# A change to a kernel

A Trainium2 kernel in Tile. Each change is traced through the code before it is run; then its result is given, and at the end why.

## The inputs

From the reference program:

~~~python
D_MODEL = 1024
BATCH = 1
SEQ = 1024
DEPTH = 1
DEC_BATCH = 1
DEC_SEQ = 64
PAST_LEN = 512
CHUNK = 64
N_META = 16
HEAD_DIM = 64
D_ATT = D_MODEL // 2
D_CONV = D_MODEL - D_ATT
N_HEADS = D_ATT // HEAD_DIM
N_KV = 2
GROUP = N_HEADS // N_KV
KV_DIM = N_KV * HEAD_DIM
WINDOW = 128
BAND_CHUNKS = -(-WINDOW // CHUNK) + 1
CONV_W = 31
RMS_EPS = 1e-6
LN_EPS = 1e-5
ATTN_SCALE = HEAD_DIM ** -0.5
SPLIT_IDX = [D_ATT, D_ATT + KV_DIM, D_ATT + 2 * KV_DIM, 2 * D_ATT + 2 * KV_DIM,
             2 * D_ATT + 2 * KV_DIM + 2 * D_CONV]
D_IN = 2 * D_ATT + 2 * KV_DIM + 3 * D_CONV
kernel_name = "hymba_swa_sink_conformer_conv_stream_step"
_drawn_inputs = setup_inputs
def setup_inputs(seed: int = 0) -> dict:
    key = jax.random.key(seed)
    ks = jax.random.split(key, 18)
    rows = min(WINDOW, PAST_LEN)
    f32 = jnp.float32
    nrm = lambda k, shp: jax.random.normal(k, shp, f32)
    return {
        "x_prompt": nrm(ks[0], (BATCH, SEQ, D_MODEL)),
        "x_sample": nrm(ks[1], (DEC_BATCH, DEC_SEQ, D_MODEL)),
        "cache_k": nrm(ks[2], (DEPTH, DEC_BATCH, rows, N_KV, HEAD_DIM)),
        "cache_v": nrm(ks[3], (DEPTH, DEC_BATCH, rows, N_KV, HEAD_DIM)),
        "state_conv": 0.5 * nrm(ks[4], (DEPTH, DEC_BATCH, CONV_W - 1, D_CONV)),
        "meta_tokens": nrm(ks[5], (N_META, D_MODEL)),
        "g_pre": 1.0 + 0.05 * nrm(ks[6], (DEPTH, D_MODEL)),
        "w_in": nrm(ks[7], (DEPTH, D_MODEL, D_IN)) * D_MODEL ** -0.5,
        "sinks": 0.5 * nrm(ks[8], (DEPTH, N_HEADS)),
        "g_att": 1.0 + 0.05 * nrm(ks[9], (DEPTH, D_ATT)),
        "conv_w": nrm(ks[10], (DEPTH, CONV_W, D_CONV)) * CONV_W ** -0.5,
        "ln_g": 1.0 + 0.05 * nrm(ks[11], (DEPTH, D_CONV)),
        "ln_b": 0.02 * nrm(ks[12], (DEPTH, D_CONV)),
        "w_pw": nrm(ks[13], (DEPTH, D_CONV, D_CONV)) * D_CONV ** -0.5,
        "g_conv": 1.0 + 0.05 * nrm(ks[14], (DEPTH, D_CONV)),
        "w_out": nrm(ks[15], (DEPTH, D_ATT + D_CONV, D_MODEL)) * (D_ATT + D_CONV) ** -0.5,
        "g_post": 1.0 + 0.05 * nrm(ks[16], (DEPTH, D_MODEL)),
    }
def setup_inputs(seed=0):
    import zlib
    import numpy as np
    out = dict(_drawn_inputs(seed))
    spreads = {}
    factors = {'sinks': 8.0, 'ln_b': 5.586}
    for name, (base, spread) in spreads.items():
        noise = np.random.default_rng([zlib.crc32(name.encode()), seed]).standard_normal(out[name].shape)
        drawn = base * np.exp(spread * noise) if base else spread * noise
        out[name] = __import__('jax').numpy.asarray(drawn.astype(out[name].dtype))
    for name, factor in factors.items():
        out[name] = (out[name] * factor).astype(out[name].dtype)
    return out
~~~

## The kernel

This version passes the check below. Lines that stand in the diff are not repeated here, as marked.

~~~python
from contextlib import ExitStack, contextmanager
import numpy as np
import concourse.bass as bass
import concourse.tile as tile
from concourse import mybir
from concourse.masks import make_identity
from concourse._compat import with_exitstack
F32 = mybir.dt.float32
F32R = mybir.dt.float32r
AF = mybir.ActivationFunctionType
ALU = mybir.AluOpType
P = 128
D = 1024
SEQ = 1024
DEC = 64
META = 16
NTOK = SEQ + DEC + META
NQ = SEQ + DEC
KT = D // P
HD = 64
NH = 8
W = 31
LEFT = W - 1
UW = LEFT + SEQ + LEFT + DEC
HW = UW - LEFT
SOFF = SEQ + LEFT
CH = ((0, 384), (384, 768), (768, NTOK))
LNC = ((0, 280), (280, 560), (560, 840), (840, HW))
NCHUNK = SEQ // HD
NKEY = 192 + META + 1
RMS_EPS = 1e-6
LN_EPS = 1e-5
QT, AT, BT, GAT, GBT = 0, 4, 8, 12, 16
KM, VM = 20, 21
@with_exitstack
def layer_kernel(ctx: ExitStack, tc: tile.TileContext, x, w_in, w_pw, w_out, vec, g_post,
                 bias_in, cache_kT, cache_k, cache_v, stateT,
                 y_p, y_s, nk_p, nv_p, nc_p, nk_s, nv_s, nc_s):
    nc = tc.nc
    @contextmanager
    def prio(p):
        old = tc.cur_priority
# ... lines 43 to 48 stand in the diff
    m4 = ctx.enter_context(tc.tile_pool(name="m4", bufs=2))
    sm = ctx.enter_context(tc.tile_pool(name="sm", bufs=2))
    psum = ctx.enter_context(tc.tile_pool(name="psum", bufs=1, space=bass.MemoryType.PSUM))
    def ps_tile(tag, bufs, name):
        return psum.tile([P, 512], F32, tag=tag, bufs=bufs, name=name)
    def chunks(ap):
        return ap.rearrange("p (c q) -> p c q", q=HD)
    def mm_ps(name):
# ... lines 57 to 62 stand in the diff
    nc.vector.memset(ones_m, 1.0 / 512.0)
    mhalf = const.tile([P, 1], F32, name="mhalf")
    nc.vector.memset(mhalf, -0.5)
    eps_ln = const.tile([P, 1], F32, name="eps_ln")
    nc.vector.memset(eps_ln, LN_EPS)
    warm = const.tile([P, 1], F32, name="warm")
    nc.scalar.activation(warm, mhalf, AF.Sigmoid)
    vt = const.tile([P, 28 + 4 * W], F32, name="vec_t")
    bias = const.tile([P, 4, NKEY], F32, name="bias")
    kw = [const.tile([P, NKEY], F32, name=f"kw{i}") for i in range(3)]
    vB = [const.tile([P, P], F32, name=f"vB{i}") for i in range(2)]
    vcache = const.tile([P, P], F32, name="vcache")
    kTb = const.tile([P, NTOK], F32, name="kTb")
    vTb = const.tile([P, NTOK], F32, name="vTb")
    qb = const.tile([P, NCHUNK + 1, 4, HD], F32, name="qb")
    H = const.tile([P, 4, HW], F32, name="H")
    sqc = const.tile([P, HW], F32, name="sqc")
    ra = const.tile([P, 9], F32, name="ra")
    rc = const.tile([P, 9], F32, name="rc")
    g_pre = vt[:, 0:8]
    g_ac = vt[:, 8:16]
    ln_g = vt[:, 16:20]
    ln_b = vt[:, 20:24]
    snk = vt[:, 24:28]
    def conv_w(i, j):
        return vt[:, 28 + i * W + j:29 + i * W + j]
    def load_w(src, name):
        raw = wp.tile([P, KT, P], F32, tag="wraw", bufs=2, name=f"wraw{name}")
        nc.sync.dma_start(raw, src.rearrange("p (k c) -> p k c", k=KT))
        hi = wp.tile([P, KT, P], F32R, tag="whi", name=f"whi{name}")
        lo = wp.tile([P, KT, P], F32R, tag="wlo", name=f"wlo{name}")
        nc.scalar.activation(hi, raw, AF.Copy)
        nc.gpsimd.tensor_tensor(out=lo, in0=raw, in1=hi.bitcast(F32), op=ALU.subtract)
        return hi, lo
    def load_in(mi):
        return load_w(w_in[mi], f"{mi}")
    def xrows(T):
        return P if T < 8 else NTOK - 8 * P
    xT = []
    xis = {}
    def load_x(T):
        r = xrows(T)
        xi = slot(("T", "P", "B")[T % 3], f"x{T}", (P, D))
        nc.sync.dma_start(xi[:r], x[T * P:T * P + r])
        xis[T] = xi
    def rstd_of(dst, ss, r, n):
        nc.vector.tensor_scalar(out=ss[:r, 0:1], in0=ss[:r, 0:1], scalar1=1.0 / n, scalar2=RMS_EPS,
                                op0=ALU.mult, op1=ALU.add)
        nc.gpsimd.tensor_tensor(out=dst[:r], in0=ss[:r, 0:1], in1=mhalf[:r], op=ALU.pow)
# ... lines 112 to 158 stand in the diff
            s, e = max(c0, a), min(c1, b)
            if s < e:
# ... lines 161 to 185 stand in the diff
        nc.sync.dma_start(nc_s[:, i * P:(i + 1) * P], so[:LEFT, P:2 * P])
    def conv(i):
        u = us[i]
        h = H[:, i, :]
        nc.vector.tensor_scalar(out=h, in0=u[:, 0:HW], scalar1=conv_w(i, 0), scalar2=None,
                                op0=ALU.mult)
# ... lines 192 to 217 stand in the diff
            nc.scalar.activation(H[:, i, a:b], H[:, i, a:b], AF.Silu, scale=ln_g[:, i:i + 1],
                                 bias=ln_b[:, i:i + 1])
    def pointwise(n, wpw):
        a, b = LNC[n]
        w = b - a
        hc = H[:, :, a:b]
        zh = slot("T", f"zh{n}", (P, 4, 280), F32R)
        zl = slot("P", f"zl{n}", (P, 4, 280), F32R)
        nc.scalar.activation(zh[:, :, :w], hc, AF.Copy)
        nc.vector.tensor_tensor(out=zl[:, :, :w], in0=hc, in1=zh[:, :, :w].bitcast(F32),
                                op=ALU.subtract)
        for m in range(4):
            hi, lo = wpw[m // 2]
            off = 4 * (m % 2)
# ... lines 232 to 238 stand in the diff
                if m == 0:
                    nc.scalar.activation(sqc[:, a:b], ps[:, :w], AF.Square)
                else:
                    t = sm.tile([P, 384], F32, tag="gate", bufs=4, name=f"csq{n}_{m}")
                    nc.scalar.activation(t[:, :w], ps[:, :w], AF.Square)
# ... lines 244 to 256 stand in the diff
        t0 = c * HD
        if sample:
            kt = kw[2]
            nc.gpsimd.tensor_copy(kt[:, P:192], kTb[:, SEQ:NQ])
# ... lines 261 to 283 stand in the diff
            for g in range(2):
                i = 2 * g + j
                nc.vector.tensor_tensor_reduce(
                    out=T[:, i, lo:], in0=sps[g][:, j * 256 + lo:j * 256 + NKEY],
                    in1=bias[:, i, lo:], scale=-0.125, scalar=3.0e38, op0=ALU.add, op1=ALU.min,
                    accum_out=st[:, i:i + 1])
                nc.scalar.activation(T[:, i, lo:], T[:, i, lo:], AF.Exp, scale=-1.0,
                                     bias=st[:, i:i + 1], accum_out=st[:, 4 + i:5 + i])
        nc.vector.reciprocal(st[:, 8:12], st[:, 4:8])
# ... lines 293 to 318 stand in the diff
        if Tt not in asq:
            asq[Tt] = sm.tile([P, 4, P], F32, tag="asq", bufs=2, name=f"asq{Tt}")
        o = (c % 2) * HD
        nc.scalar.activation(asq[Tt][:, :, o:o + HD], av4, AF.Square)
        if c % 2 or sample:
            w = HD if sample else P
# ... lines 325 to 368 stand in the diff
                                scalar2=None, op0=ALU.mult)
    nc.scalar.dma_start(kw[2][:, 0:P], cache_kT)
# ... lines 371 to 390 stand in the diff
    nc.sync.dma_start(nk_p, so[:, 0:P])
# ... lines 392 to 428 stand in the diff
    wo = {}
    order = [4, 5, 6, 7, 0, 1, 2, 3]
    for pz in range(3):
        ks = order[3 * pz:3 * pz + 3]
        bt = bigp.tile([P, len(ks), 2, D], F32R, tag=f"big{pz}", name=f"wo{pz}")
        for i, k in enumerate(ks):
            raw = wp.tile([P, KT * P], F32, tag="wraw", bufs=2, name=f"woraw{k}")
            nc.sync.dma_start(raw, w_out[k])
            hi = bt[:, i, 0, :]
            lo = bt[:, i, 1, :]
            nc.scalar.activation(hi, raw, AF.Copy, scale=g_ac[:, k:k + 1])
            nc.vector.scalar_tensor_tensor(out=lo, in0=raw, scalar=g_ac[:, k:k + 1],
                                           in1=hi.bitcast(F32), op0=ALU.mult, op1=ALU.subtract)
            wo[k] = (hi, lo)
    gp = slot("B", "gpost", (P, D))
    nc.sync.dma_start(gp, g_post.broadcast_to([P, D]))
    for T in range(9):
        r = P if T < 8 else HD
        t0 = T * P
        h0 = T * P if T < 8 else SOFF
# ... lines 449 to 455 stand in the diff
            d = mh[:, 4 * half:4 * half + 4, :r]
            dl = ml[:, 4 * half:4 * half + 4, :r]
            if half:
                src = H[:, :, h0:h0 + r]
            else:
                src = qb[:, 2 * T:2 * T + r // HD].rearrange("p c t q -> p t c q")
                d = d.rearrange("p t (c q) -> p t c q", q=HD)
                dl = dl.rearrange("p t (c q) -> p t c q", q=HD)
            nc.scalar.activation(d, src, AF.Copy)
            nc.vector.tensor_tensor(out=dl, in0=src, in1=d.bitcast(F32), op=ALU.subtract)
        xi = slot("T", f"xr{T}", (P, D))
        nc.sync.dma_start(xi[:r], x[t0:t0 + r])
        y = slot("B", f"y{T}", (P, D))
        ss = sm.tile([P, 3], F32, tag="yss", bufs=3, name=f"yss{T}")
        for j in range(2):
            for half in (1, 0):
                ps = mm_ps(f"y{T}_{j}_{half}")
# ... lines 473 to 480 stand in the diff
                        nc.scalar.activation(ys, ps[:r, :], AF.Copy, scale=rc[:r, T:T + 1])
                    else:
                        nc.vector.scalar_tensor_tensor(out=ys, in0=ps[:r, :], scalar=ra[:r, T:T + 1],
                                                       in1=ys, op0=ALU.mult, op1=ALU.add)
            nc.scalar.activation(vTb[:r, j * 512:(j + 1) * 512], ys, AF.Square, accum_out=ss[:r, j:j + 1])
            nc.vector.tensor_tensor(out=ys, in0=ys, in1=gp[:r, j * 512:(j + 1) * 512], op=ALU.mult)
        rstd_y(ss, r)
        o = slot("P", f"o{T}", (P, D))
        for j in range(2):
            js = slice(j * 512, (j + 1) * 512)
            nc.vector.scalar_tensor_tensor(out=o[:r, js], in0=y[:r, js], scalar=ss[:r, 2:3], in1=xi[:r, js],
                                           op0=ALU.mult, op1=ALU.add)
            dst = y_p[t0:t0 + r] if T < 8 else y_s
            nc.sync.dma_start(dst[:, js], o[:r, js])
_OUTS = [(1024, 1024), (64, 1024), (128, 128), (128, 128), (30, 512),
         (128, 128), (128, 128), (30, 512)]
_SHAPES = [(1, 1024, 1024), (1, 64, 1024), (1, 1, 128, 2, 64), (1, 1, 128, 2, 64),
           (1, 1, 30, 512), (1, 1, 128, 2, 64), (1, 1, 128, 2, 64), (1, 1, 30, 512)]
def _head_cols(base):
    return [np.r_[base + 64 * t:base + 64 * t + 64, base + 64 * (t + 4):base + 64 * (t + 4) + 64]
            for t in range(4)]
def _plain_cols(base, n):
    return [np.arange(base + 128 * i, base + 128 * (i + 1)) for i in range(n)]
def _layout(inputs):
    f = {k: np.asarray(v) for k, v in inputs.items()}
    x = np.concatenate([f["x_prompt"][0], f["x_sample"][0], f["meta_tokens"]], axis=0)
    w = f["w_in"][0].reshape(8, 128, -1)
    cols = (_head_cols(0) + _plain_cols(1280, 4) + _plain_cols(1792, 4) + _head_cols(768)
            + _plain_cols(2304, 4) + _plain_cols(512, 2))
    w_in = np.stack([w[:, :, c].transpose(1, 0, 2).reshape(128, 1024) for c in cols])
    hrow = np.concatenate(_head_cols(0))
    orow = np.concatenate([hrow, np.arange(512, 1024)])
    w_out = f["w_out"][0][orow].reshape(8, 128, 1024)
    pw = f["w_pw"][0].reshape(4, 128, 2, 2, 128)
    w_pw = pw.transpose(2, 1, 3, 0, 4).reshape(2, 128, 1024)
    fm = lambda a: a.reshape(-1, 128).T
    sinks = f["sinks"][0].reshape(4, 2)
    vec = np.concatenate([
        fm(f["g_pre"][0]), fm(f["g_att"][0][hrow]), fm(f["g_conv"][0]), fm(f["ln_g"][0]),
        fm(f["ln_b"][0]), np.repeat(sinks.T, 64, axis=0),
        f["conv_w"][0].reshape(31, 4, 128).transpose(2, 1, 0).reshape(128, 124)], axis=1)
    bias = np.zeros((2, 64, 4, NKEY), np.float32)
    dist = np.abs(np.arange(64)[:, None] + 128 - np.arange(192)[None, :]).astype(np.float32)
    for i in range(4):
        for h2 in range(2):
            bias[h2, :, i, :192] = -8.0 * 2.0 ** -(2 * i + h2 + 1) * dist
    st = f["state_conv"][0, 0].reshape(30, 4, 128).transpose(2, 1, 0)
    ck = f["cache_k"][0, 0].reshape(128, 128)
    cv = f["cache_v"][0, 0].reshape(128, 128)
    return [x, w_in, w_pw, w_out, vec, f["g_post"].reshape(1, 1024),
            bias.reshape(128, 4, NKEY), ck.T, ck, cv, st]
_IN_NAMES = ["x", "w_in", "w_pw", "w_out", "vec", "g_post", "bias", "cache_kT", "cache_k",
             "cache_v", "stateT"]
def kernel(**inputs):
    import concourse.bacc as _bacc
    from concourse.bass_utils import run_bass_kernel_spmd as _run
    nc = _bacc.Bacc("TRN2", target_bir_lowering=False, num_devices=1)
    arrays, args = {}, []
    for name, a in zip(_IN_NAMES, _layout(inputs)):
        a = np.ascontiguousarray(a)
        arrays[f"in_{name}_dram"] = a
        args.append(nc.dram_tensor(f"in_{name}_dram", a.shape, mybir.dt.from_np(a.dtype),
                                   kind="ExternalInput").ap())
    for i, shape in enumerate(_OUTS):
        args.append(nc.dram_tensor(f"out_{i}_dram", shape, F32, kind="ExternalOutput").ap())
    with tile.TileContext(nc) as tc:
        layer_kernel(tc, *args)
    r = _run(nc, [arrays], core_ids=[0])
    return tuple(np.asarray(r.results[0][f"out_{i}_dram"]).reshape(s) for i, s in enumerate(_SHAPES))
~~~

## The check

Each version is built for the chip and then run in the instruction-level simulator with its race detector on. The run must end, and the outputs must be finite and agree with the reference within bounds. A version can fail by a data race, a semaphore race, a deadlock, NaN or inf, wrong values, a read of memory that it has not written, or a refusal by the build. The simulator fills memory that was never written with NaN and refuses most reads of bytes that still belong to an earlier tile. Tile gives a tile its slot at its first write; tiles of one tag take their slots in the order in which the code first writes them, while other ready work may be reordered; a deadlock over slots is found when the kernel is built.

## Change 1, to the kernel above

~~~diff
--- before.py
+++ after.py
@@ -43,6 +43,10 @@
         tc.cur_priority = p
         yield
         tc.cur_priority = old
+    def mm(*a, **k):
+        return tc.keep_in_program_order(nc.tensor.matmul(*a, **k))
+    def tp(*a, **k):
+        return tc.keep_in_program_order(nc.tensor.transpose(*a, **k))
     const = ctx.enter_context(tc.tile_pool(name="const", bufs=1))
     bigp = ctx.enter_context(tc.tile_pool(name="bigp", bufs=1))
     wp = ctx.enter_context(tc.tile_pool(name="wp", bufs=2))
@@ -57,6 +61,8 @@
         return ps_tile("mm", 3, name)
     def slot(tag, name, shape=(P, 1152), dt=F32):
         return m4.tile(list(shape), dt, tag=tag, bufs=4 if tag == "B" else 2, name=name)
+    URG = -100000
+    CONV = 500000
     ident = const.tile([P, P], F32, name="ident")
     make_identity(nc, ident)
     ones_m = const.tile([P, P], F32, name="ones_m")
@@ -112,47 +118,60 @@
     def rstd_y(ss, r):
         nc.vector.tensor_tensor(out=ss[:r, 0:1], in0=ss[:r, 0:1], in1=ss[:r, 1:2], op=ALU.add)
         rstd_of(ss[:, 2:3], ss, r, D)
-    def prep_chunk(n):
+    def prep_stats(n):
         c0, c1 = CH[n]
-        xt = bigp.tile([P, KT, 2, c1 - c0], F32R, tag=f"big{n}", name=f"xT{n}")
-        xT.append(xt)
-        xns = []
+        xT.append(bigp.tile([P, KT, 2, c1 - c0], F32R, tag=f"big{n}", name=f"xT{n}"))
         for T in range(3 * n, 3 * n + 3):
             r = xrows(T)
             xi = xis[T]
             ss = sm.tile([P, 2], F32, tag="ss", bufs=3, name=f"ss{T}")
-            if T % 3 == 1:
-                nc.vector.tensor_tensor_reduce(out=kTb[:r, :D], in0=xi[:r], in1=xi[:r],
-                                               scale=1.0, scalar=0.0, op0=ALU.mult, op1=ALU.add,
-                                               accum_out=ss[:r, 0:1])
-            else:
-                nc.scalar.activation(vTb[:r, :D], xi[:r], AF.Square, accum_out=ss[:r, 0:1])
+            nc.scalar.activation(vTb[:r, :D], xi[:r], AF.Square, accum_out=ss[:r, 0:1])
             rstd_of(ss[:, 1:2], ss, r, D)
             nc.vector.tensor_scalar(out=xi[:r], in0=xi[:r], scalar1=ss[:r, 1:2], scalar2=None,
                                     op0=ALU.mult)
-            xns.append((xi, r))
-        w = c1 - c0
-        for k in range(KT):
-            ps = ps_tile("s" if k % 2 else "pt", 2, f"xps{n}_{k}")
-            for i, (xn, r) in enumerate(xns):
-                nc.tensor.transpose(ps[:, i * P:i * P + r], xn[:r, k * P:(k + 1) * P], ident[:r, :r])
-            nc.scalar.activation(xt[:, k, 0, :w], ps[:, :w], AF.Copy, scale=g_pre[:, k:k + 1])
-            nc.vector.scalar_tensor_tensor(out=xt[:, k, 1, :w], in0=ps[:, :w],
-                                           scalar=g_pre[:, k:k + 1],
-                                           in1=xt[:, k, 0, :w].bitcast(F32),
-                                           op0=ALU.mult, op1=ALU.subtract)
-    def gemm(mi, n, w):
-        hi, lo = w
+    def xps(n, k):
+        w = CH[n][1] - CH[n][0]
+        xt = xT[n]
+        ps = ps_tile("s" if k % 2 else "pt", 2, f"xps{n}_{k}")
+        for i, T in enumerate(range(3 * n, 3 * n + 3)):
+            r = xrows(T)
+            tp(ps[:, i * P:i * P + r], xis[T][:r, k * P:(k + 1) * P], ident[:r, :r])
+        nc.scalar.activation(xt[:, k, 0, :], ps[:, :w], AF.Copy, scale=g_pre[:, k:k + 1])
+        nc.vector.scalar_tensor_tensor(out=xt[:, k, 1, :], in0=ps[:, :w],
+                                       scalar=g_pre[:, k:k + 1], in1=xt[:, k, 0, :].bitcast(F32),
+                                       op0=ALU.mult, op1=ALU.subtract)
+    def unit(mi, n, w, done):
         c0, c1 = CH[n]
         if mi not in (KM, VM) and not (AT <= mi < GAT):
             c1 = min(c1, NQ)
         wd = c1 - c0
-        ps = mm_ps(f"g{mi}_{n}")
-        for k in range(KT):
-            for s, (lw, part) in enumerate(((hi, 0), (hi, 1), (lo, 0))):
-                nc.tensor.matmul(ps[:, :wd], lhsT=lw[:, k, :], rhs=xT[n][:, k, part, :wd],
-                                 start=(k == 0 and s == 0), stop=(k == KT - 1 and s == 2))
-        return ps, c0, c1
+        box = []
+        def step(k, s):
+            def go():
+                hi, lo = w()
+                if not box:
+                    box.append(mm_ps(f"g{mi}_{n}"))
+                lw, part = ((hi, 0), (hi, 1), (lo, 0))[s]
+                mm(box[0][:, :wd], lhsT=lw[:, k, :], rhs=xT[n][:, k, part, :wd],
+                   start=(k == 0 and s == 0), stop=(k == KT - 1 and s == 2))
+                if k == KT - 1 and s == 2:
+                    with prio(URG):
+                        done(box[0], n, c0, c1)
+            return go
+        return [step(k, s) for k in range(KT) for s in range(3)]
+    def lazy(mi):
+        box = []
+        def get():
+            if not box:
+                box.append(load_in(mi))
+            return box[0]
+        return get
+    queue = []
+    def fill(k):
+        for _ in range(min(k, len(queue))):
+            queue.pop(0)()
+    def drain():
+        fill(len(queue))
     def ucols(c0, c1):
         out = []
         for a, b, off in ((0, SEQ, LEFT), (SEQ, NQ, 2 * LEFT), (NQ, NTOK, LEFT - NTOK)):
@@ -161,25 +180,36 @@
                 out.append((s, e, s + off))
         return out
     us = {}
-    def glu(i, n, wa, wb):
-        if n == 0:
+    def ab_units(i):
+        wa, wb = lazy(AT + i), lazy(BT + i)
+        out = []
+        pas = {}
+        def start():
             us[i] = u = slot("B", f"u{i}")
             nc.vector.memset(u[:, 0:LEFT - META], 0.0)
             nc.sync.dma_start(u[:, LEFT + SEQ:LEFT + SEQ + LEFT], stateT[:, i, :])
-        u = us[i]
-        pa, c0, c1 = gemm(AT + i, n, wa)
-        pb, _, _ = gemm(BT + i, n, wb)
-        with prio(URG):
+        def done_a(ps, n, c0, c1):
+            pas[n] = ps
+        def done_b(pb, n, c0, c1):
+            if n == 0:
+                start()
+            u = us[i]
             sg = sm.tile([P, 384], F32, tag="gate", bufs=4, name=f"sg{i}_{n}")
             nc.scalar.activation(sg[:, :c1 - c0], pb[:, :c1 - c0], AF.Sigmoid)
             for s, e, o in ucols(c0, c1):
-                nc.vector.tensor_tensor(out=u[:, o:o + e - s], in0=pa[:, s - c0:e - c0],
+                nc.vector.tensor_tensor(out=u[:, o:o + e - s], in0=pas[n][:, s - c0:e - c0],
                                         in1=sg[:, s - c0:e - c0], op=ALU.mult)
+            if n == 2:
+                with prio(CONV + 1000 * i):
+                    conv(i)
+        for n in range(3):
+            out.append((unit(AT + i, n, wa, done_a), unit(BT + i, n, wb, done_b)))
+        return out
     def conv_outs(i):
         u = us[i]
         ps = ps_tile("pt", 2, f"uo{i}")
-        nc.tensor.transpose(ps[:LEFT, 0:P], u[:, SEQ:SEQ + LEFT], ident)
-        nc.tensor.transpose(ps[:LEFT, P:2 * P], u[:, UW - LEFT:UW], ident)
+        tp(ps[:LEFT, 0:P], u[:, SEQ:SEQ + LEFT], ident)
+        tp(ps[:LEFT, P:2 * P], u[:, UW - LEFT:UW], ident)
         so = sm.tile([P, 2 * P], F32, tag="gate", bufs=4, name=f"uso{i}")
         nc.scalar.activation(so[:LEFT], ps[:LEFT, :2 * P], AF.Copy)
         nc.sync.dma_start(nc_p[:, i * P:(i + 1) * P], so[:LEFT, 0:P])
@@ -192,26 +222,32 @@
         for j in range(1, W):
             nc.vector.scalar_tensor_tensor(out=h, in0=u[:, j:j + HW], scalar=conv_w(i, j), in1=h,
                                            op0=ALU.mult, op1=ALU.add)
-    def ln(n):
+    lnt = {}
+    def ln_mean(n):
         a, b = LNC[n]
         w = b - a
         hc = H[:, :, a:b]
-        def bc(ap):
-            return ap.unsqueeze(1).broadcast_to([P, 4, w])
-        sq = slot("T", f"lnsq{n}", (P, 4, 280))
+        sq = lnt[n] = slot("T", f"lnsq{n}", (P, 4, 280))
         nc.gpsimd.tensor_tensor(out=sq[:, 0:2, :w], in0=hc[:, 0:2], in1=hc[:, 2:4], op=ALU.add)
         nc.gpsimd.tensor_tensor(out=sq[:, 2, :w], in0=sq[:, 0, :w], in1=sq[:, 1, :w], op=ALU.add)
-        mu = ps_tile("av", 1, f"mu{n}")
-        nc.tensor.matmul(mu[:, :w], lhsT=ones_m, rhs=sq[:, 2, :w], start=True, stop=True)
-        nc.vector.tensor_tensor(out=hc, in0=hc, in1=bc(mu[:, :w]), op=ALU.subtract)
+        mu = ps_tile("pt", 2, f"mu{n}")
+        mm(mu[:, :w], lhsT=ones_m, rhs=sq[:, 2, :w], start=True, stop=True)
+        nc.vector.tensor_tensor(out=hc, in0=hc, in1=mu[:, :w].unsqueeze(1).broadcast_to([P, 4, w]),
+                                op=ALU.subtract)
         nc.scalar.activation(sq[:, :, :w], hc, AF.Square)
         nc.gpsimd.tensor_tensor(out=sq[:, 0:2, :w], in0=sq[:, 0:2, :w], in1=sq[:, 2:4, :w], op=ALU.add)
         nc.gpsimd.tensor_tensor(out=sq[:, 2, :w], in0=sq[:, 0, :w], in1=sq[:, 1, :w], op=ALU.add)
-        var = ps_tile("av", 1, f"var{n}")
-        nc.tensor.matmul(var[:, :w], lhsT=ones_m, rhs=sq[:, 2, :w], start=True, stop=True)
+    def ln_var(n):
+        a, b = LNC[n]
+        w = b - a
+        hc = H[:, :, a:b]
+        sq = lnt[n]
+        var = ps_tile("pt", 2, f"var{n}")
+        mm(var[:, :w], lhsT=ones_m, rhs=sq[:, 2, :w], start=True, stop=True)
         nc.scalar.activation(sq[:, 0, :w], var[:, :w], AF.Sqrt, bias=eps_ln)
         nc.vector.reciprocal(sq[:, 1, :w], sq[:, 0, :w])
-        nc.vector.tensor_tensor(out=hc, in0=hc, in1=bc(sq[:, 1, :w]), op=ALU.mult)
+        nc.vector.tensor_tensor(out=hc, in0=hc, in1=sq[:, 1, :w].unsqueeze(1).broadcast_to([P, 4, w]),
+                                op=ALU.mult)
     def ln_silu(n):
         a, b = LNC[n]
         for i in range(4):
@@ -232,7 +268,7 @@
             ps = mm_ps(f"pw{n}_{m}")
             for k in range(4):
                 for s, (lw, z) in enumerate(((hi, zh), (hi, zl), (lo, zh))):
-                    nc.tensor.matmul(ps[:, :w], lhsT=lw[:, off + k, :], rhs=z[:, k, :w],
+                    mm(ps[:, :w], lhsT=lw[:, off + k, :], rhs=z[:, k, :w],
                                      start=(k == 0 and s == 0), stop=(k == 3 and s == 2))
             with prio(URG):
                 nc.vector.tensor_copy(H[:, m, a:b], ps[:, :w])
@@ -244,13 +280,15 @@
                     nc.gpsimd.tensor_tensor(out=sqc[:, a:b], in0=sqc[:, a:b], in1=t[:, :w], op=ALU.add)
     def row_rstd(src, r, dst, name):
         ps = ps_tile("av", 1, name)
-        nc.tensor.matmul(ps[:r, 0:2], lhsT=src, rhs=ones_m[:, 0:2], start=True, stop=True)
+        mm(ps[:r, 0:2], lhsT=src, rhs=ones_m[:, 0:2], start=True, stop=True)
         t = sm.tile([P, 1], F32, tag="rr", bufs=2, name=name + "t")
         nc.vector.tensor_scalar(out=t[:r], in0=ps[:r, 0:1], scalar1=RMS_EPS, scalar2=None,
                                 op0=ALU.add)
         nc.gpsimd.tensor_tensor(out=dst[:r], in0=t[:r], in1=mhalf[:r], op=ALU.pow)
     asq = {}
-    def att_chunk(c):
+    kb = HD + META
+    att = {}
+    def att_scores(c):
         sample = c == NCHUNK
         lo = 0 if sample else max(0, P - HD * c)
         ka = P - lo
@@ -261,23 +299,12 @@
         else:
             kt = kw[c % 2]
             nc.gpsimd.tensor_copy(kt[:, lo:192], kTb[:, t0 - P + lo:t0 + HD])
-        vps = ps_tile("pt", 2, f"vps{c}")
-        vb = vB[c % 2]
-        if sample:
-            va = vcache
-        elif ka:
-            nc.tensor.transpose(vps[:ka, P:2 * P], vTb[:, t0 - P + lo:t0], ident)
-            va = sm.tile([P, P], F32, tag="va", bufs=2, name=f"va{c}")
-        nc.tensor.transpose(vps[:HD, 0:P], vTb[:, t0:t0 + HD], ident)
-        nc.scalar.activation(vb[:HD], vps[:HD, 0:P], AF.Copy)
-        if ka and not sample:
-            nc.scalar.activation(va[:ka], vps[:ka, P:2 * P], AF.Copy)
         sps = [ps_tile("s", 2, f"s{c}_{g}") for g in range(2)]
         for j in range(2):
             for g in range(2):
-                nc.tensor.matmul(sps[g][:, j * 256 + lo:j * 256 + NKEY],
-                                 lhsT=qb[g * HD:(g + 1) * HD, c, 2 * j:2 * j + 2, :],
-                                 rhs=kt[g * HD:(g + 1) * HD, lo:NKEY], start=True, stop=True)
+                mm(sps[g][:, j * 256 + lo:j * 256 + NKEY],
+                   lhsT=qb[g * HD:(g + 1) * HD, c, 2 * j:2 * j + 2, :],
+                   rhs=kt[g * HD:(g + 1) * HD, lo:NKEY], start=True, stop=True)
         T = slot("T", f"T{c}", (P, 4, NKEY))
         st = sm.tile([P, 12], F32, tag="st", bufs=2, name=f"st{c}")
         for j in range(2):
@@ -293,26 +320,43 @@
         for i in range(4):
             nc.vector.tensor_scalar(out=T[:, i, lo:], in0=T[:, i, lo:], scalar1=st[:, 8 + i:9 + i],
                                     scalar2=None, op0=ALU.mult)
+        att[c] = (sample, lo, ka, t0, T)
+    def att_transpose(c):
+        sample, lo, ka, t0, T = att[c]
         pt = slot("P", f"PT{c}", (P, 2, 512))
         if ka:
             pa = ps_tile("pt", 2, f"pa{c}")
             for i in range(4):
-                nc.tensor.transpose(pa[:ka, i * P:(i + 1) * P], T[:, i, lo:P], ident)
+                tp(pa[:ka, i * P:(i + 1) * P], T[:, i, lo:P], ident)
             nc.scalar.activation(pt[:ka, 0, :], pa[:ka, :], AF.Copy)
         pb = ps_tile("pt", 2, f"pb{c}")
-        kb = HD + META
         for i in range(4):
-            nc.tensor.transpose(pb[:kb, i * P:(i + 1) * P], T[:, i, P:P + kb], ident)
+            tp(pb[:kb, i * P:(i + 1) * P], T[:, i, P:P + kb], ident)
         nc.vector.tensor_copy(pt[:kb, 1, :], pb[:kb, :])
+        vps = ps_tile("av", 1, f"vps{c}")
+        vb = vB[c % 2]
+        va = None
+        if sample:
+            va = vcache
+        elif ka:
+            tp(vps[:ka, P:2 * P], vTb[:, t0 - P + lo:t0], ident)
+            va = sm.tile([P, P], F32, tag="va", bufs=2, name=f"va{c}")
+        tp(vps[:HD, 0:P], vTb[:, t0:t0 + HD], ident)
+        nc.scalar.activation(vb[:HD], vps[:HD, 0:P], AF.Copy)
+        if ka and not sample:
+            nc.scalar.activation(va[:ka], vps[:ka, P:2 * P], AF.Copy)
+        att[c] += (pt, va, vb)
+    def att_values(c):
+        sample, lo, ka, t0, T, pt, va, vb = att[c]
         av = ps_tile("av", 1, f"av{c}")
         for part in range(2):
             for g in range(2):
                 if part == 0 and ka:
-                    nc.tensor.matmul(av[g * HD:(g + 1) * HD, :256], lhsT=va[:ka, g * HD:(g + 1) * HD],
-                                     rhs=pt[:ka, 0, g * 256:(g + 1) * 256], start=True, stop=False)
+                    mm(av[g * HD:(g + 1) * HD, :256], lhsT=va[:ka, g * HD:(g + 1) * HD],
+                       rhs=pt[:ka, 0, g * 256:(g + 1) * 256], start=True, stop=False)
                 if part == 1:
-                    nc.tensor.matmul(av[g * HD:(g + 1) * HD, :256], lhsT=vb[:kb, g * HD:(g + 1) * HD],
-                                     rhs=pt[:kb, 1, g * 256:(g + 1) * 256], start=(ka == 0), stop=True)
+                    mm(av[g * HD:(g + 1) * HD, :256], lhsT=vb[:kb, g * HD:(g + 1) * HD],
+                       rhs=pt[:kb, 1, g * 256:(g + 1) * 256], start=(ka == 0), stop=True)
         av4 = av[:, :256].rearrange("p (t q) -> p t q", t=4)
         nc.scalar.activation(qb[:, c], av4, AF.Copy)
         Tt = c // 2
@@ -325,44 +369,33 @@
             s = asq[Tt]
             nc.gpsimd.tensor_tensor(out=s[:, 0:2, :w], in0=s[:, 0:2, :w], in1=s[:, 2:4, :w], op=ALU.add)
             nc.gpsimd.tensor_tensor(out=s[:, 0, :w], in0=s[:, 0, :w], in1=s[:, 1, :w], op=ALU.add)
-            row_rstd(s[:, 0, :w], w, ra[:, Tt:Tt + 1], f"ra{Tt}")
-    URG = -100000
+    def att_stats(Tt):
+        w = HD if Tt == 8 else P
+        row_rstd(asq[Tt][:, 0, :w], w, ra[:, Tt:Tt + 1], f"ra{Tt}")
     nc.scalar.dma_start(vt, vec)
-    wa = load_in(AT)
     for T in range(3):
         load_x(T)
-    wb = load_in(BT)
-    prep_chunk(0)
+    ab = ab_units(0)
+    prep_stats(0)
     for T in range(3, 6):
         load_x(T)
-    prep_chunk(1)
-    glu(0, 0, wa, wb)
+    for k in range(KT):
+        xps(0, k)
+    prep_stats(1)
     for T in range(6, 9):
         load_x(T)
-    prep_chunk(2)
-    glu(0, 1, wa, wb)
-    glu(0, 2, wa, wb)
-    conv_outs(0)
-    conv(0)
-    def do_ab(i):
-        wa, wb = load_in(AT + i), load_in(BT + i)
-        for n in range(3):
-            glu(i, n, wa, wb)
-        conv_outs(i)
-        conv(i)
-    def do_kv(mi, dst):
-        w = load_in(mi)
-        for n in range(3):
-            ps, c0, c1 = gemm(mi, n, w)
-            with prio(URG):
-                nc.scalar.activation(dst[:, c0:c1], ps[:, :c1 - c0], AF.Copy)
-    def do_q(t):
-        w = load_in(QT + t)
-        for n in range(3):
-            ps, c0, c1 = gemm(QT + t, n, w)
-            with prio(URG):
-                nc.scalar.activation(qb[:, c0 // HD:c1 // HD, t, :], chunks(ps[:, :c1 - c0]), AF.Copy)
-    do_ab(1)
+    for n in range(3):
+        ua, ub = ab[n]
+        queue.extend(ua + ub)
+        if n == 1:
+            prep_stats(2)
+        if n < 2:
+            fill(36)
+            for k in range(KT):
+                xps(n + 1, k)
+                if k % 2:
+                    fill(3)
+        drain()
     nc.scalar.dma_start(bias, bias_in)
     for t in range(4):
         nc.vector.tensor_scalar(out=bias[:, t, NKEY - 1:NKEY], in0=snk[:, t:t + 1], scalar1=8.0,
@@ -371,20 +404,60 @@
     nc.scalar.dma_start(vcache, cache_v)
     nc.scalar.dma_start(nk_s[0:64], cache_k[64:128])
     nc.scalar.dma_start(nv_s[0:64], cache_v[64:128])
-    do_kv(KM, kTb)
-    do_kv(VM, vTb)
+    def add_ab(i):
+        for ua, ub in ab_units(i):
+            queue.extend(ua + ub)
+    def add_kv(mi, dst):
+        w = lazy(mi)
+        for n in range(3):
+            queue.extend(unit(mi, n, w, lambda ps, n, c0, c1: nc.scalar.activation(
+                dst[:, c0:c1], ps[:, :c1 - c0], AF.Copy)))
+    def add_q(t):
+        w = lazy(QT + t)
+        for n in range(3):
+            queue.extend(unit(QT + t, n, w, lambda ps, n, c0, c1: nc.scalar.activation(
+                qb[:, c0 // HD:c1 // HD, t, :], chunks(ps[:, :c1 - c0]), AF.Copy)))
+    gbs = {}
+    def add_gb(t):
+        w = lazy(GBT + t)
+        def done(ps, n, c0, c1):
+            if n == 0:
+                gbs[t] = slot("B", f"gb{t}")
+            nc.scalar.activation(gbs[t][:, c0:c1], ps[:, :c1 - c0], AF.Copy)
+        for n in range(3):
+            queue.extend(unit(GBT + t, n, w, done))
+    def add_ga(t):
+        w = lazy(GAT + t)
+        def done(ps, n, c0, c1):
+            gt = sm.tile([P, 384], F32, tag="gate", bufs=4, name=f"ga{t}_{n}")
+            nc.scalar.activation(gt[:, :c1 - c0], ps[:, :c1 - c0], AF.Silu)
+            dst = qb[:, c0 // HD:c1 // HD, t, :]
+            nc.gpsimd.tensor_tensor(out=dst, in0=dst, in1=chunks(gt[:, :c1 - c0]), op=ALU.mult)
+        for n in range(3):
+            queue.extend(unit(GAT + t, n, w, done))
+    add_ab(1)
+    fill(12)
+    conv_outs(0)
+    drain()
+    add_kv(KM, kTb)
+    fill(12)
+    conv_outs(1)
+    add_kv(VM, vTb)
+    drain()
+    add_q(0)
+    fill(12)
     for i in range(3):
         nc.gpsimd.tensor_copy(kw[i][:, 192:208], kTb[:, NQ:NTOK])
         nc.gpsimd.memset(kw[i][:, 208:209], 0.0)
     mps = ps_tile("pt", 2, "mps")
-    nc.tensor.transpose(mps[:META, :P], vTb[:, NQ:NTOK], ident)
+    tp(mps[:META, :P], vTb[:, NQ:NTOK], ident)
     for i in range(2):
         nc.scalar.activation(vB[i][64:64 + META], mps[:META, :P], AF.Copy)
     ops_ = ps_tile("pt", 2, "ops")
-    nc.tensor.transpose(ops_[:, 0:P], kTb[:, SEQ - P:SEQ], ident)
-    nc.tensor.transpose(ops_[:, P:2 * P], vTb[:, SEQ - P:SEQ], ident)
-    nc.tensor.transpose(ops_[:HD, 2 * P:3 * P], kTb[:, SEQ:NQ], ident)
-    nc.tensor.transpose(ops_[:HD, 3 * P:4 * P], vTb[:, SEQ:NQ], ident)
+    tp(ops_[:, 0:P], kTb[:, SEQ - P:SEQ], ident)
+    tp(ops_[:, P:2 * P], vTb[:, SEQ - P:SEQ], ident)
+    tp(ops_[:HD, 2 * P:3 * P], kTb[:, SEQ:NQ], ident)
+    tp(ops_[:HD, 3 * P:4 * P], vTb[:, SEQ:NQ], ident)
     so = slot("P", "kvo", (P, 512))
     nc.scalar.activation(so[:, 0:256], ops_[:, 0:256], AF.Copy)
     nc.scalar.activation(so[:HD, 256:512], ops_[:HD, 256:512], AF.Copy)
@@ -392,37 +465,50 @@
     nc.sync.dma_start(nv_p, so[:, P:2 * P])
     nc.sync.dma_start(nk_s[64:128], so[:HD, 2 * P:3 * P])
     nc.sync.dma_start(nv_s[64:128], so[:HD, 3 * P:4 * P])
+    add_q(1)
+    add_ab(2)
+    drain()
+    add_q(2)
+    fill(12)
+    conv_outs(2)
+    add_q(3)
+    drain()
+    add_ab(3)
     for t in range(4):
-        do_q(t)
-    att_chunk(NCHUNK)
-    for c in range(NCHUNK):
-        att_chunk(c)
-    do_ab(2)
-    do_ab(3)
+        add_gb(t)
+    order = [NCHUNK] + list(range(NCHUNK))
+    n3 = 6 * 24
+    for i in range(len(order) + 1):
+        if i < len(order):
+            att_scores(order[i])
+        fill(8)
+        if i:
+            att_transpose(order[i - 1])
+        fill(8)
+        if i:
+            att_values(order[i - 1])
+        fill(4)
+        if i >= 2:
+            c = order[i - 2]
+            if c % 2 or c == NCHUNK:
+                att_stats(c // 2)
+        fill(6)
+        if i == 7:
+            conv_outs(3)
+    drain()
+    att_stats(7)
+    for t in range(4):
+        add_ga(t)
     for n in range(4):
-        ln(n)
-    gbs = []
-    for t in range(4):
-        w = load_in(GBT + t)
-        gt = slot("B", f"gb{t}")
-        gbs.append(gt)
-        for n in range(3):
-            ps, c0, c1 = gemm(GBT + t, n, w)
-            with prio(URG):
-                nc.scalar.activation(gt[:, c0:c1], ps[:, :c1 - c0], AF.Copy)
+        fill(24)
+        ln_mean(n)
+        fill(24)
+        ln_var(n)
+    drain()
     for n in range(4):
         ln_silu(n)
     for t in range(4):
         nc.scalar.activation(gbs[t][:, :NQ], gbs[t][:, :NQ], AF.Silu)
-    for t in range(4):
-        w = load_in(GAT + t)
-        for n in range(3):
-            ps, c0, c1 = gemm(GAT + t, n, w)
-            with prio(URG):
-                gt = sm.tile([P, 384], F32, tag="gate", bufs=4, name=f"ga{t}_{n}")
-                nc.scalar.activation(gt[:, :c1 - c0], ps[:, :c1 - c0], AF.Silu)
-            dst = qb[:, c0 // HD:c1 // HD, t, :]
-            nc.gpsimd.tensor_tensor(out=dst, in0=dst, in1=chunks(gt[:, :c1 - c0]), op=ALU.mult)
     wpw = [load_w(w_pw[mp], f"pw{mp}") for mp in range(2)]
     for n in range(4):
         pointwise(n, wpw)
@@ -449,7 +535,6 @@
         for t in range(4):
             dst = H[:, t, h0:h0 + r]
             nc.gpsimd.tensor_tensor(out=dst, in0=dst, in1=gbs[t][:, t0:t0 + r], op=ALU.mult)
-        row_rstd(sqc[:, h0:h0 + r], r, rc[:, T:T + 1], f"rc{T}")
         mh = wp.tile([P, KT, P], F32R, tag="whi", name=f"mh{T}")
         ml = wp.tile([P, KT, P], F32R, tag="wlo", name=f"ml{T}")
         for half in range(2):
@@ -473,8 +558,13 @@
                 for k in range(4 * half, 4 * half + 4):
                     hi, lo = wo[k]
                     for s, (lw, rh) in enumerate(((mh, hi), (ml, hi), (mh, lo))):
-                        nc.tensor.matmul(ps[:r, :], lhsT=lw[:, k, :r], rhs=rh[:, j * 512:(j + 1) * 512],
+                        mm(ps[:r, :], lhsT=lw[:, k, :r], rhs=rh[:, j * 512:(j + 1) * 512],
                                          start=(k == 4 * half and s == 0), stop=(k == 4 * half + 3 and s == 2))
+                if T == 0 and j == 0 and half == 1 or j == 1 and half == 0 and T < 8:
+                    Tn = T + j
+                    rn = P if Tn < 8 else HD
+                    hn = Tn * P if Tn < 8 else SOFF
+                    row_rstd(sqc[:, hn:hn + rn], rn, rc[:, Tn:Tn + 1], f"rc{Tn}")
                 ys = y[:r, j * 512:(j + 1) * 512]
                 with prio(URG):
                     if half == 1:
~~~

### Trace

1. The diff, hunk by hunk.
- `mm`, `tp`: TensorE calls kept in program order; `URG`, `CONV` priorities.
- `prep_chunk` split into `prep_stats` and `xps`; `gemm` becomes 24 queued closures per `unit`; `lazy` defers `load_in` (tags wraw, whi, wlo, 2 slots each).
- `ab_units`: `start()` and `conv(i)` move into `done_b`; `u` on tag B (4 slots).
- `ln` split; `mu`, `var` move from PSUM tag av to pt; `sq` (tag T) lives across a `fill(24)`.
- `att_chunk` split in four; `vps` moves from pt to av.
- Driver rewritten; `gbs` (tag B) filled during attention.
- `row_rstd` for `rc` moves within the output loop, behind the matmuls.

2. Prologue, tags T, P, B. x0, x3, x6 take T (2 slots), x1, x4, x7 take P (2), x2, x5, x8 take B (4). x6 needs x0's slot, released by `xps(0, k)`, which needs only `prep_stats(0)`. `u0` is created at step 48 of n=0: `fill(36)` plus 4×3 reaches it after `xps(1, 7)`. B then has seen x2, x5, x8, u0, four tiles for four slots. `prep_stats(2)` precedes `xps(2, k)` in the n=1 trip, so `xT[2]` exists and `xis[6..8]` are scaled before their transposes.

3. Weight loads behind x6 in the code: `wa()` is first called at `fill(36)`, after `load_x(6..8)`. Those wait on `xps(0, ·)` only, which needs no weight. No cycle forms.

4. Shapes in `xps`: `xt[:, k, 0, :]` has width c1-c0 = 384, 384, 336, equal to `w`. For n=2 the rows are 128, 128, 80, sum 336.

5. whi/wlo slots. Queue order is a0, b0, a1, b1, a2, b2, so two weight pairs are live. The next pair needs `wa`'s slot, released after unit a2, earlier in TensorE order. For mm (3 banks): a0's bank is released by the multiply in `done_b` for n=0, which needs `u0` to have a slot. That makes B the tag to follow.

6. Tag B in first-write order: x2, x5, x8, u0, u1, u2, u3, gb0..gb3, gpost, y. Is any `u` starved? u1 takes x2's slot, u2 x5's, u3 x8's, gb0 u0's, gb1 u1's, gb2 u2's, gb3 u3's. Each u is released by `conv(i)` and `conv_outs(i)`. `conv` needs only `u`, `vt` and `H`; its priority delays it but blocks nothing. The placement of `conv_outs(3)` decides gb3.

7. Attention loop count. The queue holds 144 (ab3) + 4×72 = 432 steps; each trip pops 8+8+4+6 = 26; 18 trips pop 468. `done_b` for n=2 runs at step 144, in trip i=5 (131..156). `conv_outs(3)` follows trip 7, at step 208, after the writes of `u3` columns 1024..1053 and 1118..1147. gb3's first write comes at step 144+216+24 = 384, trip 14. The transposes that free u3 are earlier in TensorE order, so gb3 gets its slot once `conv(3)` ends. `n3` is never read.

8. `conv_outs(0..2)`: each follows a `drain()` that finished its `ab` units plus `fill(12)`. Columns SEQ..SEQ+29 come from chunk 2 at offset LEFT (768..1023 to 798..1053), and UW-LEFT.. from the sample at offset 60 (1084..1147). All are written earlier in code.

9. kv section. `add_kv(VM)`, `drain()` stand before the `kw`, `mps`, `ops_` lines, so `kTb`, `vTb` are complete. `vTb[:r, :D]` as scratch ends with `prep_stats(2)`. All four q units drain before `att_scores`. The lambdas close over `dst` and `t` as function arguments, one per call.

10. Attention pipeline, tags T and st. Trip i: scores(i), transpose(i-1), values(i-1). T(i) needs T(i-2)'s slot, freed by transpose(i-2) in trip i-1. Score banks of trip i free once the reduce has T(i). PT(i-1) needs PT(i-3)'s slot, freed by values two trips back; `kvo` frees by its DMAs.

11. Does `vB` get overwritten early? `order` gives c=16 then c=0, both `vB[0]` and parity 0. Code order: transpose(16), values(16) in trip 1, transpose(0) in trip 2. The write of `vb[:HD]` follows the read in code, and Tile tracks that on a const tile. For `kw`: scores(0) uses kw[0], the sample kw[2], and scores(c+2) rewrites after scores(c) read. `qb[:, c]` is read by scores(c) one trip before values(c) overwrites it.

12. The single av bank. Order in a trip: vps, av, ra. vps frees after the two ScalarE copies into `vb` and `va`, which the av matmuls need anyway. `va` (2 slots) waits on values two chunks back. av frees after the copy into `qb` and the Square into `asq`. Bank total: mm 3 + s 2 + pt 2 + av 1 = 8, unchanged.

13. Can `asq` (2 slots) starve and hold av? Trip 1 creates asq8; trip 2 creates asq0 and runs `att_stats(8)` (order[0]=16). Trip 3: values(1). Trip 4: values(2) creates asq1 in asq8's freed slot, then c=order[2]=1 gives stats(0). Trip 6: values(4) creates asq2 in asq0's slot, freed in trip 4. Trip 16: c=13, stats(6). Trip 17: values(15), c=order[15]=14, even, no stats; `att_stats(7)` follows the loop. All nine `ra` columns get written, each after its two GpSimd sums into `s[:, 0, :w]`.

14. Groups sharing a bank. The Trainium skill, PSUM — Partial Sum Buffer, states that a first matmul clears written-bits over its bank and written quadrants only. Fill steps land in mm banks, other tiles than av. In av, g=0 writes partitions 0..63 and g=1 64..127, separate quadrants; for c=0, ka=0 and part 1 carries `start=True`. The vps transposes finish before av takes the bank.

15. LN with ga units. `add_ga` multiplies into `qb` after all values. `mu`, `var` alternate over pt's 2 slots, each read at once. lnsq(n) lives through `ln_var(n)`; lnsq(n+2) takes its slot later. `ln_mean` needs all four `conv`, issued long before. 288 steps, 192 popped in the loop, the rest by `drain()`. Silu and Sqrt now alternate; the Trainium skill, ScalarE: Activation LUTs, says the compiler places a table load before each activation needing one.

16. `rc` in the output loop. The condition parses as (T==0, j==0, half==1) or (j==1, half==0, T<8). The first gives Tn=0, placed before the read `scale=rc[:r, T:T + 1]` in the same half==1 trip. The second gives Tn=T+1 = 1..8, with Tn=8 using rn=64, hn=SOFF, ahead of trip T+1's read. The matmuls into the mm tile beside it wait on nothing from its av tile; for T=0 the tile's reader does, through `rc`. The last writes to `sqc` fall in lines 393 to 428, partly left out; no diff line alters them, and they precede this loop.

17. gpost on B: gb0..gb3 fill all four slots until their last readers. The printed reader `gbs[t][:, t0:t0 + r]` runs each T through 8, while gpost and y0 need B slots from T=0. Those multiplies need no y on GpSimd, and nothing in this arrangement is changed by the diff, but `mh`/`ml` read H after them. The multiplies for all T depend only on `H` and `gbs`, and Tile may reorder ready work, so they can all run first and free the four slots; TensorE order does not involve them.

18. Weighing. No certain fault turned up. The riskiest new access is gb3's first write into u3's slot under forced TensorE order, closed by `if i == 7: conv_outs(3)` at step 208 against step 384. A slot deadlock from scheduling under the new priorities remains possible, around B and the mm banks. The forecast is a pass.

Verdict before the run: it passes the check (chance of passing: 66 in 100).

### Result

The version passed the check.

## Why change 1 passed

A near version deadlocked:

~~~text
DeadlockException: Deadlock detected!
Tile lnsq0_2951 (needed by I-2952, InstTensorTensor from kernel.py::231) is waiting for a slot of tag 'B' of pool 'm4' (bufs=4); all of that tag's slots are held by gb0_2035, gb1_2266, gb2_2483, gb3_2721.
Tile whi14_3141 (needed by I-3143, InstActivation from kernel.py::100) is waiting for a slot of tag 'whi' of pool 'wp' (bufs=2); all of that tag's slots are held by whi12_2919, whi13_3032.
Tile wrawpw0_3353 (needed by I-3354, InstDMACopy from kernel.py::97) is waiting for a slot of tag 'wraw' of pool 'wp' (bufs=2); all of that tag's slots are held by wraw14_3139, wraw15_3243.
[cut]
~~~

From that version to this one:

~~~diff
--- before.py
+++ after.py
@@ -228,5 +228,5 @@
         w = b - a
         hc = H[:, :, a:b]
-        sq = lnt[n] = slot("B", f"lnsq{n}", (P, 4, 280))
+        sq = lnt[n] = slot("T", f"lnsq{n}", (P, 4, 280))
         nc.gpsimd.tensor_tensor(out=sq[:, 0:2, :w], in0=hc[:, 0:2], in1=hc[:, 2:4], op=ALU.add)
         nc.gpsimd.tensor_tensor(out=sq[:, 2, :w], in0=sq[:, 0, :w], in1=sq[:, 1, :w], op=ALU.add)
~~~

The rule comes from the code and the message: a tag holds at most its slot count of live tiles, and when all of its slots are held a new tile waits until a holder's last use has finished. `slot` gives B four slots and T two. The change moves `add_gb(t)` ahead of attention, so gb0 to gb3 hold all four B slots while `ln_mean` runs. In the earlier kernel `ln(n)` stood before the gb tiles were created.

The near version put `sq` on "B". Its message shows lnsq0 waiting for B, held by gb0_2035, gb1_2266, gb2_2483 and gb3_2721. The printed last reader of each gb tile, `in1=gbs[t][:, t0:t0 + r]`, also reads `H`. `H` passes through `ln_mean`, `ln_var`, `ln_silu` and `pointwise` first, so that reader needs lnsq0, which closes the cycle. The whi14 and wrawpw0 waits are likely downstream: the `mu0` matmul stalls TensorE, held in program order, before whi12's last matmuls (24 of 72 steps popped). Tile found this while building, so no program resulted.

The line `slot("T", f"lnsq{n}", (P, 4, 280))` avoids it. T's previous holders are the last two attention tiles, T14 and T15, freed by `att_transpose` before `ln_mean(0)`. lnsq(n+2) waits only on `ln_var(n)`, which the code places earlier.

On a chip. No chip run of this version is shown, and a pass in the simulator leaves that open.

The trace in hindsight. Step 15 placed lnsq on a two-slot rotation freed by `ln_var(n)`, and step 17 saw gb0..gb3 filling B, but the two were not joined into the risk the near version shows. Step 17's "nothing in this arrangement is changed by the diff" holds for gpost and y0, which follow the four gb tiles on B in both versions. It passes over one change: the gb tiles now take B before `ln_mean`, where before they followed `ln(n)`. Step 16 is false in calling lines 393 to 428 "partly left out": they all stand in the diff, and the writes to `sqc` are printed in `pointwise`, which is called before the output loop. The pass settles the slot-deadlock doubt of step 18 and gpost's wait on B for this build.

To carry over. When a change moves the first write of long-lived tiles earlier so that they fill a tag, list every tile first written on that tag after them and before their last readers, and check that none of those feeds the readers.
